# A change to a kernel

A Trainium2 kernel in raw Bass. Each change is traced through the code before it is run; then its result is given, and at the end why.

## The inputs

From the reference program:

~~~python
D_MODEL = 1024
BATCH = 1
SEQ = 1024
DEPTH = 2
CHUNK = 64
CONV_W = 4
EPS = 1e-6
F32 = jnp.float32
GDN_HEADS = 4
GDN_DK = 128
GDN_DV = 128
GDN_W = GDN_HEADS * GDN_DV
SSD_HEADS = 16
SSD_P = 64
SSD_N = 128
SSD_GROUPS = 2
SSD_W = SSD_HEADS * SSD_P
RET_HEADS = 4
RET_DK = 128
RET_DV = 128
RET_W = RET_HEADS * RET_DV
ROPE_BASE = 10000.0
MIX_W = GDN_W + SSD_W + RET_W
GDN_SIZES = [GDN_HEADS * GDN_DK, GDN_HEADS * GDN_DK, GDN_W, GDN_W, GDN_HEADS, GDN_HEADS]
SSD_SIZES = [SSD_W, SSD_GROUPS * SSD_N, SSD_GROUPS * SSD_N, SSD_W, SSD_HEADS]
RET_SIZES = [RET_HEADS * RET_DK, RET_HEADS * RET_DK, RET_W, RET_W]
IN_SIZES = GDN_SIZES + SSD_SIZES + RET_SIZES
N_IN = sum(IN_SIZES)
GDN_CONV_CH = 2 * GDN_HEADS * GDN_DK + GDN_W
SSD_CONV_CH = SSD_W + 2 * SSD_GROUPS * SSD_N
kernel_name = "hybrid_gdn_ssd_retention_parallel_groups"
_drawn_inputs = setup_inputs
def setup_inputs(seed: int = 0) -> dict:
    key = jax.random.key(seed)
    ks = jax.random.split(key, 16)
    nrm = jax.random.normal
    def inv_softplus_dt(k, shape):
        dt = jnp.exp(jax.random.uniform(k, shape, F32, np.log(1e-3), np.log(1e-1)))
        return dt + jnp.log(-jnp.expm1(-dt))
    return {
        "x": nrm(ks[0], (BATCH, SEQ, D_MODEL), F32),
        "pre_norm": 1.0 + 0.05 * nrm(ks[1], (DEPTH, D_MODEL), F32),
        "post_norm": 1.0 + 0.05 * nrm(ks[2], (DEPTH, D_MODEL), F32),
        "w_in": nrm(ks[3], (DEPTH, D_MODEL, N_IN), F32) * D_MODEL ** -0.5,
        "gdn_conv": nrm(ks[4], (DEPTH, CONV_W, GDN_CONV_CH), F32) * CONV_W ** -0.5,
        "gdn_A_log": jnp.log(jax.random.uniform(ks[5], (DEPTH, GDN_HEADS), F32, 1.0, 16.0)),
        "gdn_dt_bias": inv_softplus_dt(ks[6], (DEPTH, GDN_HEADS)),
        "gdn_norm": 1.0 + 0.05 * nrm(ks[7], (DEPTH, GDN_DV), F32),
        "ssd_conv": nrm(ks[8], (DEPTH, CONV_W, SSD_CONV_CH), F32) * CONV_W ** -0.5,
        "ssd_conv_b": 0.02 * nrm(ks[9], (DEPTH, SSD_CONV_CH), F32),
        "ssd_A_log": jnp.log(jax.random.uniform(ks[10], (DEPTH, SSD_HEADS), F32, 1.0, 16.0)),
        "ssd_dt_bias": inv_softplus_dt(ks[11], (DEPTH, SSD_HEADS)),
        "ssd_D": 1.0 + 0.1 * nrm(ks[12], (DEPTH, SSD_HEADS), F32),
        "ssd_norm": 1.0 + 0.05 * nrm(ks[13], (DEPTH, SSD_W), F32),
        "ret_norm": 1.0 + 0.05 * nrm(ks[14], (DEPTH, RET_DV), F32),
        "w_out": nrm(ks[15], (DEPTH, MIX_W, D_MODEL), F32) * MIX_W ** -0.5,
    }
def setup_inputs(seed=0):
    import zlib
    import numpy as np
    out = dict(_drawn_inputs(seed))
    spreads = {}
    factors = {'gdn_norm': 2.947, 'ret_norm': 3.054, 'ssd_conv_b': 3.076}
    for name, (base, spread) in spreads.items():
        noise = np.random.default_rng([zlib.crc32(name.encode()), seed]).standard_normal(out[name].shape)
        drawn = base * np.exp(spread * noise) if base else spread * noise
        out[name] = __import__('jax').numpy.asarray(drawn.astype(out[name].dtype))
    for name, factor in factors.items():
        out[name] = (out[name] * factor).astype(out[name].dtype)
    return out
~~~

## The kernel

This version passes the check below. Parts that the changes do not touch are left out, as marked.

~~~python
from contextlib import ExitStack
import numpy as np
import concourse.bass as bass
from concourse import mybir
ALU = mybir.AluOpType
ACT = mybir.ActivationFunctionType
F32 = mybir.dt.float32
F32R = mybir.dt.float32r
P = 128
D, SEQ, DEPTH = 1024, 1024, 2
HALF = 512
NT = HALF // P
KD = D // P
PARTS = DEPTH * SEQ // HALF
EPS = 1e-6
GH, SH, RH = 4, 16, 4
# ... lines 17 to 20 left out
NSM = GH + NDEC
LEVELS = 7
TAPS = 4
GROUPS = 4
PC = 256
N_GDN_PC, N_GZ, N_BC, N_SZ, N_SX, N_RET = 6, 2, 2, 2, 2, 8
PIECES = ([("gz", 0)] + [("gdn", i) for i in range(4)] + [("gz", 1)] + [("gdn", i) for i in range(4, N_GDN_PC)]
# ... lines 28 to 31 left out
W_RING = 2
Q = KD
SBUF = 224 * 1024 - 1
UNITS = D // PC
SLOTS = 2
MIX_BANKS = (2, 3, 4, 5, 6)
LAM = [1.0 - 2.0 ** (-5.0 - h) for h in range(RH)]
C_ID, C_UP, C_LOW, C_ONE, C_LEV = 0, 128, 256, 384, 512
# ... lines 40 to 45 left out
C_END = C_ZERO + 4
# ... lines 47 to 50 left out
def constants():
# ... lines 52 to 55 left out
    c[:, C_LOW:C_LOW + P] = r[:, None] > r[None, :]
    c[:, C_ONE:C_ONE + P] = 1.0
# ... lines 58 to 64 stand in the diff
        c[:, C_QD + h * P:C_QD + (h + 1) * P] = (lam ** (r + 1.0))[None, :]
        c[:, C_KD + h] = lam ** (P - 1.0 - r) * DK ** -0.5
    c[:, C_LEV:C_LEV + P] *= -1.0
    c[:, C_PW:C_PW + 8] = -0.5
    c[:, C_PW2:C_PW2 + 8] = np.repeat([0.5, -0.5], 4)
    half = DK // 2
# ... lines 71 to 107 left out
def front_steps():
# ... lines 109 to 119 left out
    for p in range(PARTS):
        for i, piece in enumerate(PIECES):
            for half in range(2):
                last = p + 1 < PARTS and (i, half) == (len(PIECES) - 1, 1)
                needs = list(frees(p, i, half))
# ... lines 125 to 129 left out
                if p and (i, half) == (0, 0):
                    add(("norm", p, 2), ("rescale", p, 2), *needs)
                if i == len(PIECES) - 2 and p + 1 < PARTS:
# ... lines 133 to 139 stand in the diff
                        add(("scale", p + 1, 2 + (q > 3)))
                    if p and (i, half, q) == (0, 0, 1):
                        add(("norm", p, 3), ("rescale", p, 3))
# ... lines 143 to 148 left out
                if (i, half) == (0, 1):
                    add(("small", p))
    return out
def make_plan():
# ... lines 153 to 159 stand in the diff
        if shared:
            clock["port"] = begin + work - 100
        return clock[engine] + 60
    def act(work, *after, table=None):
        if table and table != clock["table"]:
# ... lines 165 to 170 stand in the diff
        if k == "proj":
# ... lines 172 to 178 stand in the diff
        if k == "norm":
            return [("normed", p, r[0])]
# ... lines 181 to 186 left out
        if k in ("gdn_decay", "gdn_turn"):
            return [("small2", p) if k == "gdn_decay" else ("silu", 24 * p + 3 * r[0] + 2)]
# ... lines 189 to 195 stand in the diff
            return [("state", p, r[0], r[1] - 1), ("kq", p, r[0])] if r[1] else [("kq", p, r[0])]
        if k == "gdn_v":
            return [("resid", p, *r), ("xt", p, r[0], LEVELS), ("vb", p, r[0])]
# ... lines 199 to 222 left out
        if k in ("ssd_norm2", "ssd_norm3"):
            return [(k, p, r[0])]
# ... lines 225 to 231 stand in the diff
            return [("ret_qk", p, r[0])]
        if k == "ret_o":
# ... lines 234 to 240 left out
        return []
    def play(step):
# ... lines 243 to 249 stand in the diff
        def mark(name, time):
            at[name] = time
# ... lines 252 to 259 left out
        elif k == "norm":
            mark("n", pe(8 * TURN))
# ... lines 262 to 268 stand in the diff
        elif k == "small":
            mark("n", pe(24 * 233))
# ... lines 271 to 279 left out
        elif k == "proj":
            i, half, q = r
            n = len(PIECES) * p + i
            end = pe(SLICE)
# ... lines 284 to 287 left out
            was, clock["conv"] = clock.get("conv"), None
# ... lines 289 to 295 stand in the diff
                mark(("begun", 24 * p + m), act(650))
                clock["conv"] = 24 * p + m
# ... lines 298 to 321 left out
        elif k == "gdn_gram":
            mark("n", pe(8 * LINE))
# ... lines 324 to 331 stand in the diff
            mark("n", pe(4 * TURN))
            mark(("x", p, r[0], 1), act(560, "n"))
            mark(("xt", p, r[0], 1), 0)
            mark(("vb", p, r[0]), dve(900, "rstd"))
# ... lines 336 to 348 stand in the diff
            mark(("x", p, h, lv + 1) if lv < LEVELS - 1 else ("xt", p, h, LEVELS), dve(640, "n"))
        elif k == "gdn_s":
# ... lines 351 to 365 left out
        elif k in ("gdn_fin2", "ret_fin2"):
# ... lines 367 to 435 left out
        elif k == "final":
# ... lines 437 to 449 stand in the diff
        for chain, s in side_steps(step):
            sides[chain].append(s)
        if step[0] == "mix_turn":
            outs.extend(("out", *step[1:3], u, tp) for u in range(UNITS) for tp in range(NT // 2))
    def known(step):
        k, p = step[:2]
        r = step[2:]
        need = {"gdn_turn": lambda: half_after(p, AT["gdn", (3 * r[0] + 2) // 2], (3 * r[0] + 2) % 2),
                "gdn_decay": lambda: ("small2", p),
                "gdn_p": lambda: ("gdn_fin1", p, r[0] - 1) if r[1] == 1 and r[0] else None,
                "gdn_fin1": lambda: ("proj", p, AT["gz", r[0] // 2], 1, Q - 1),
                "bc_turn": lambda: half_after(p, AT["bc", N_BC - 1], 1),
                "x_turn": lambda: half_after(p, AT["sx", r[0], N_SX - 1], 1),
                "ssd_l": lambda: ("gdn_fin1", p, GH - 1),
                "ssd_y": lambda: ("ssd_mask", p, *r),
                "mix_turn": lambda: (("gdn_fin3", p, GH - 1), ("ssd_norm3", p, 0), ("ssd_norm3", p, 1), ("ret_fin3", p, RH - 1))[r[0]],
                "ret_turn": lambda: ("proj", p, AT["ret", 2 * r[0] + 1], 1, Q - 1),
                "ret_o": lambda: ("ret_fin3", p, r[0] - 1) if r[0] and not r[1] else None}.get(k)
        need = need and need()
        if k == "ssd_y" and ("proj", p, AT["sz", r[0], N_SZ - 1], 1, Q - 1) not in done:
            return False
        if k == "x_turn" and r[0] == 0 and ("gdn_fin1", p, GH - 1) not in done:
            return False
        if k == "ret_turn" and r[0] == 0 and ("ssd_norm3", p, SG - 1) not in done:
# ... lines 474 to 480 stand in the diff
        ready = [q[0] for q in sides.values() if q and known(q[0])]
        side = min(ready, key=due) if ready else None
# ... lines 483 to 489 left out
        step = mix[mix_at] if mix_at < len(mix) and known(mix[mix_at]) else None
# ... lines 491 to 493 left out
            continue
# ... lines 495 to 516 stand in the diff
LATE = 99999
# ... lines 518 to 524 stand in the diff
        return 10 * p + (2 * PIECES[i][1] + half) // 3
    if kind == "sx":
# ... lines 527 to 537 left out
def gate_of(p, i):
    kind = PIECES[i][0]
# ... lines 540 to 553 left out
def bank_uses(step):
    k = step[0]
    if k == "norm":
        return [("mix", (*step, j)) for j in range(2)]
    if k in ("small", "small_turn", "small2", "gdn_decay", "gdn_x0", "gdn_xx", "gdn_v"):
        return [("mix", step)]
    if k == "gdn_p":
        return [("mix", step)] + [("mix", (*step, "t"))] * (step[3] > 1)
    if k == "proj":
        return [("proj", step[:4])] if step[4] == 0 else []
    if k == "out":
        return [("mix", step)]
    if k == "gdn_turn":
        return [("mix", (*step, j)) for j in "kqv"]
    if k == "gdn_s":
        return [] if no_state(step) else [("mix", (*step, j)) for j in "kq"]
    if k == "gdn_gram":
        return [("mix", (*step, j)) for j in range(2)]
    if k == "gdn_o":
        return ([("o", ("gdn_oo", *step[1:3]))] if step[3] == 0 else []) + [("mix", step)]
    if k == "mix_turn":
        return [("mix", (*step, t)) for t in range(NT)]
    if k == "bc_turn":
        return [("mix", (*step, j)) for j in range(2)]
    if k == "x_turn":
        return [("mix", (*step, c)) for c in range(NT)]
    if k == "ssd_l":
        return [("mix", (*step, j)) for j in range(2)]
    if k == "ssd_y":
        return [("mix", (*step, j)) for j in "zyw"]
    if k == "ret_turn":
        return [("mix", (*step, j)) for j in "qk"]
    if k == "ret_s":
        return [("mix", step)]
    if k == "ret_o":
        return ([("o", ("ret_oo", *step[1:3]))] if step[3] == 0 else []) + [("mix", step)]
    return []
def hybrid_kernel(nc, x, w_in, w_small, w_out, cons, rope, pars, rows, post_norm, out):
# ... lines 592 to 594 left out
    for s in plan:
        for pool, tag in bank_uses(s):
            banks = pools[pool]
            bank_of[tag] = banks[counts[pool] % len(banks)]
# ... lines 599 to 604 stand in the diff
        def sem(name):
            return ctx.enter_context(nc.semaphore(name))
        ps = ctx.enter_context(nc.psum_tensor("ps", [P, 8, 512], F32))
        at = -(-(SBUF - nc.sbuf_bytes_remaining) // 32) * 32
        sb("weights", W_RING * KD * PC + 2 * 4 * PC)
        wr = nc.alloc_sbuf_tensor_at("w_loaded", [P, W_RING, KD * PC], F32, offset=at)
        w_lo = nc.alloc_sbuf_tensor_at("w_low", [P, W_RING, KD * PC], F32R, offset=at)
# ... lines 612 to 614 left out
        con = sb("con", C_END)
        par = sb("par", DEPTH, Q_END)
        row = sb("row", DEPTH, R_END)
# ... lines 618 to 624 stand in the diff
        bc = sb("bc", 4, HALF)
        xfin, post = sb("xfin", D), sb("post", D)
# ... lines 627 to 648 left out
        X, XT, PP, bT0, kr, kdc, vb, bT1, aT, att, qr = (wk[:, i] for i in range(11))
# ... lines 650 to 654 left out
        xt = flat[:, 1024:3072].rearrange("p (c n) -> p c n", c=NT)
# ... lines 656 to 663 left out
        small = flat[:, 3072:3072 + NT * NSM].rearrange("p (t n) -> p t n", t=NT)
        rot = sb("rot", 512)
# ... lines 666 to 672 stand in the diff
        x_stored = [sem(f"x_stored{t}") for t in range(NT)]
# ... lines 674 to 680 stand in the diff
                 "states_clear", "w_hi_ready", "w_lo_ready", "wsm_hi_ready", "wsm_lo_ready"]
        S = {n: sem(n) for n in names}
        ident = con[:, C_ID:C_ID + P]
        upper = con[:, C_UP:C_UP + P]
# ... lines 685 to 690 left out
        def bank4(tag, n=NT):
            return bank(tag).rearrange("p (c n) -> p c n", c=n)
        def wait_filled(eng, tag):
            eng.wait_ge(filled[bank_of[tag]], use_of[tag] + 1)
        def wait_emptied(eng, tag):
            eng.wait_ge(emptied[bank_of[tag]], use_of[tag] + 1)
        def empty(ins, tag):
            ins.then_inc(emptied[bank_of[tag]], 1)
        def over_rows(a, n=NT):
            return a.unsqueeze(1).broadcast_to([P, n, a.shape[1]])
        def over_cols(a, m=P):
            return a.unsqueeze(2).broadcast_to([P, a.shape[1], m])
        def mtile(p, i, half):
            kind = PIECES[i][0]
# ... lines 705 to 716 left out
        where = {s: i for i, s in enumerate(plan)}
        units, loads = [], []
# ... lines 719 to 725 left out
        for n, u in enumerate(units):
            loads.append((where[unit_use(units[n - 2])] if n >= 2 else -1, n, u))
        for n in range(PARTS * len(PIECES)):
# ... lines 729 to 734 stand in the diff
            if p and t < 2:
                release.append(where["ssd_y", p - 1, SG - 1, NT - 1])
# ... lines 737 to 749 left out
        def slot_wait(eng, n):
# ... lines 751 to 753 left out
            if r[0] == "gdn_gram":
                wait_filled(eng, (*r, 1))
                eng.wait_ge(S["gdn_kq"], GH * r[1] + r[2] + 1)
# ... lines 757 to 767 left out
        def _(sp):
            for _, n, key in loads:
                kind, p = key[:2]
                if kind == "x":
                    if n >= 2:
                        wait_filled(sp, ("norm", (n - 2) // NT, (n - 2) % NT, 1))
                    if p and key[2] < 2:
                        wait_filled(sp, ("ssd_y", p - 1, SG - 1, NT - 1, "w"))
                    if p >= 2:
                        sp.wait_ge(x_stored[key[2]], 16 * (p - 1))
                    sp.dma_start(xin[:, n % 2, :], x_rows(p, key[2])).then_inc(x_in[n % 2], 16)
                elif kind == "rest":
                    if key[2]:
                        sp.wait_ge(S["f_done"], n)
                    elif p:
                        sp.wait_ge(S["f_done"], n)
                    sp.dma_start(xfin[:], x_rows(p, key[2])).then_inc(xf_in, 16)
                elif kind == "post":
                    if p:
                        sp.wait_ge(S["f_done"], NT * p)
                    sp.dma_start(post[:], post_norm[p // 2].partition_broadcast(P)).then_inc(post_in, 16)
                elif kind == "rope":
                    if p:
                        sp.wait_ge(S["ret_sum"], 2 * RH * p)
                    sp.dma_start(rp[:], rope[p % 2]).then_inc(rope_in, 16)
                elif kind == "store":
                    t = key[2]
                    sp.wait_ge(S["f_done"], NT * p + t + 1)
                    r = (p % 2) * HALF + t * P
                    sp.dma_start((x1 if p < 2 else out)[r:r + P, :], acc[:, t, :]).then_inc(x_stored[t], 16)
# ... lines 798 to 804 stand in the diff
                    if kind == "small":
                        sp.dma_start(wo[:, n % 2, 0:KD * NSM], w_small[p // 2].rearrange("p k n -> p (k n)")).then_inc(wo_in[n % 2], 16)
                    else:
                        sp.dma_start(wo[:, n % 2, :], w_out[p // 2, key[2], key[3]]).then_inc(wo_in[n % 2], 16)
            for t in range(NT):
                sp.wait_ge(x_stored[t], 16 * PARTS)
# ... lines 811 to 817 left out
        def _(pe):
            last_use = {}
            def opened(tag):
                if use_of[tag]:
                    pe.wait_ge(emptied[bank_of[tag]], use_of[tag])
# ... lines 823 to 825 left out
            def mm(o, a, b, start=True, stop=True):
                return nc.tensor.matmul(o, a, b, start=start, stop=stop)
# ... lines 828 to 830 left out
            for s in plan:
# ... lines 832 to 850 left out
                elif k == "small_turn":
                    wait_emptied(pe, ("small", p))
# ... lines 853 to 863 left out
                elif k == "proj":
# ... lines 865 to 875 left out
                    v, k0 = divmod(2 * q, KD)
# ... lines 877 to 883 stand in the diff
                            if wide:
                                i = mm(b, wp[:, kk, half * P:(half + 1) * P], hp[:, kk, :], st, sp_)
# ... lines 886 to 901 left out
                elif k == "gdn_decay":
                    h = s[2]
                    wait_emptied(pe, ("small2", p))
# ... lines 905 to 908 left out
                elif k == "gdn_turn":
                    h = s[2]
                    n = 10 * p + h
                    pe.wait_ge(S["silu_done"], 24 * p + 3 * h + 3)
# ... lines 913 to 929 left out
                elif k == "gdn_x0":
                    h = s[2]
                    pe.wait_ge(S["gdn_xt"], GH * p + h + 1)
                    b = opened(s)
                    for c in range(NT):
                        i = turn(b[:, c * P:(c + 1) * P], XT[:, c, :])
                    close(i, s)
# ... lines 937 to 946 stand in the diff
                        b = opened(tag)
# ... lines 948 to 950 left out
                elif k == "gdn_xx":
                    h, lv = s[2], s[3]
                    wait_emptied(pe, ("gdn_p", p, h, lv))
                    if lv > 1:
                        wait_emptied(pe, ("gdn_p", p, h, lv, "t"))
# ... lines 956 to 962 left out
                elif k == "gdn_s" and not no_state(s):
# ... lines 964 to 966 left out
                    pe.wait_ge(S["gdn_kq"], GH * p + h + 1)
# ... lines 968 to 1098 left out
        def _(dve):
# ... lines 1100 to 1119 left out
            for s in plan:
                k, p = s[0], s[1]
                l, first_half = p // 2, p % 2 == 0
                if k == "norm":
                    t = s[2]
                    for j in range(2):
                        tag = (*s, j)
                        wait_filled(dve, tag)
                        cols = slice(t * P, (t + 1) * P)
# ... lines 1129 to 1159 left out
                elif k == "proj":
                    i, half, q = s[2], s[3], s[4]
                    tag = s[:4]
                    if conv_at is not None:
# ... lines 1164 to 1167 left out
                        j, odd = divmod(q - 1, 2)
# ... lines 1169 to 1206 left out
                elif k == "gdn_decay":
# ... lines 1208 to 1211 left out
                    ts(et[:, h], et[:, h], 0.0, None, ALU.min).then_inc(S["gdn_diff"], 1)
                elif k == "gdn_turn":
# ... lines 1214 to 1216 left out
                    if n:
                        dve.wait_ge(S["gdn_rstd"], n)
                    dve.wait_ge(S["gdn_k_squares"], n + 1)
# ... lines 1220 to 1223 left out
                    wait_emptied(dve, ("small2", p))
# ... lines 1225 to 1230 left out
                    ts(gss[:, 4:8], gss[:, 4:8], EPS, None, ALU.add).then_inc(S["gdn_sums"], 1)
                    tag = (*s, "k")
                    empty(tt(kdc, bank4(tag), over_cols(dec[:, 1, :, h]), ALU.mult), tag)
                elif k == "gdn_gram":
                    h = s[2]
                    n = GH * p + h
                    own = sc[:, n % 2]
# ... lines 1238 to 1245 stand in the diff
                    wait_emptied(dve, tag)
                    chain(tt(XT, aT, over_rows(con[:, C_LEV:C_LEV + P]), ALU.mult))
                    tt(XT, XT, over_rows(ident), ALU.add).then_inc(S["gdn_xt"], 1)
# ... lines 1249 to 1251 left out
                elif k == "gdn_x0":
# ... lines 1253 to 1255 left out
                    dve.wait_ge(S["gdn_rstd"], n + 1)
# ... lines 1257 to 1261 left out
                elif k == "gdn_xx":
                    h, lv = s[2], s[3]
                    wait_filled(dve, s)
                    if lv < LEVELS - 1:
                        wait_emptied(dve, ("gdn_x0", p, h) if lv == 1 else ("gdn_xx", p, h, lv - 1))
                        empty(tt(X, X, bank4(s), ALU.subtract), s)
# ... lines 1268 to 1277 stand in the diff
                        chain(nc.vector.memset(oq[:, c, :], 0.0))
                    else:
# ... lines 1280 to 1298 left out
                elif k == "gdn_fin1":
# ... lines 1300 to 1302 left out
                    wait_emptied(dve, ("gdn_s", p, h, NT - 1, "q"))
# ... lines 1304 to 1448 left out
        def _(act):
            A = nc.scalar.activation
# ... lines 1451 to 1461 left out
            act.dma_start(con[:], cons).then_inc(loaded, 16)
# ... lines 1463 to 1466 left out
            A(nega[:], row[:, :, R_A:R_A + NDEC], ACT.Exp).then_inc(S["nega_ready"], 1)
            for s in plan:
                k, p = s[0], s[1]
                l, first_half = p // 2, p % 2 == 0
                if k == "scale":
# ... lines 1472 to 1475 left out
                    A(junk[:].rearrange("p a b -> p (a b)"), xin[:, n % 2, :], ACT.Square, accum_out=xss[:, 2 * (n % 2):2 * (n % 2) + 1]).then_inc(S["x_squares"], 1)
                elif k == "rescale":
                    n = NT * p + s[2]
                    act.wait_ge(S["x_rstd"], n + 1)
                    A(xin[:, n % 2, :], xin[:, n % 2, :], ACT.Copy, scale=xrs[:, n % 2:n % 2 + 1]).then_inc(S["x_normed"], 1)
# ... lines 1481 to 1483 left out
                elif k == "small_turn":
                    act.wait_ge(S["sm_abs"], p + 1)
                    A(sm_t[:, 1, :], sm_t[:, 5, :], ACT.Exp, scale=-1.0).then_inc(S["sm_exp"], 1)
                    A(beta[:], small[:, :, 0:GH], ACT.Exp, scale=-1.0).then_inc(S["sm_beta_exp"], 1)
# ... lines 1488 to 1496 stand in the diff
                    loaded_unit(act, ("small", p))
                    w, _, hi = wsm_parts(p)
                    A(hi, w, ACT.Copy).then_inc(S["wsm_hi_ready"], 1)
# ... lines 1500 to 1503 left out
                elif k == "proj" and s[4] == Q - 1:
# ... lines 1505 to 1507 left out
                    kind = PIECES[i][0]
# ... lines 1509 to 1511 left out
                    if mt:
                        n, m, dst = mt
                        if n >= 2:
                            act.wait_ge(S["conv_done"], (TAPS - 1) * (n - 1))
# ... lines 1516 to 1544 left out
                    if silu_of is not None:
                        n, was = silu_of
                        act.wait_ge(S["conv_done"], (TAPS - 1) * (n + 1))
                        A(was, was, ACT.Silu).then_inc(S["silu_done"], 1)
                elif k == "gdn_decay":
                    act.wait_ge(S["gdn_diff"], GH * p + s[2] + 1)
                    A(et[:, s[2]], et[:, s[2]], ACT.Exp).then_inc(S["gdn_exp"], 1)
                elif k == "gdn_turn":
# ... lines 1553 to 1557 left out
                    A(junk[:, 1, :], bank(tag), ACT.Square).then_inc(S["gdn_k_squares"], 1)
                    tag = (*s, "q")
                    wait_filled(act, tag)
                    empty(A(junk[:, 0, :], bank(tag), ACT.Square), tag)
# ... lines 1562 to 1573 stand in the diff
                    wait_filled(act, tag)
                    empty(A(oq[:, c, :], bank(tag)[:, 0:P], ACT.Copy, scale=dec[:, 0, c, h:h + 1]), tag)
                elif k == "gdn_fin1":
# ... lines 1577 to 1580 left out
                    A(fjunk[:], oq.rearrange("p c n -> p (c n)"), ACT.Square).then_inc(S["o_squares"], 1)
                elif k == "ret_fin1":
# ... lines 1583 to 1586 left out
                    A(fjunk[:], bank(oo), ACT.Square).then_inc(S["o_squares"], 1)
# ... lines 1588 to 1592 left out
                elif k == "x_turn":
                    g = s[2]
                    if g == 0:
                        act.wait_ge(S["o_gated"], GH * (p + 1))
                        act.wait_ge(S["o_squares"], 8 * p + GH)
# ... lines 1598 to 1627 left out
                elif k == "ret_turn":
# ... lines 1629 to 1637 left out
                    A(rkd, v[:, :, 1, :], ACT.Copy, scale=con[:, C_KD + h:C_KD + h + 1]).then_inc(S["ret_kd"], 1)
                elif k == "squares":
# ... lines 1640 to 1645 left out
                    A(junk[:].rearrange("p a b -> p (a b)"), acc[:, t, :], ACT.Square, accum_out=fss[:, t:t + 1]).then_inc(S["f_squares"], 1)
        @block.gpsimd
        def _(pool):
            tt, ts = nc.gpsimd.tensor_tensor, nc.gpsimd.tensor_scalar
            n_step = [0]
            def chain(ins):
# ... lines 1652 to 1660 stand in the diff
                if k == "scale":
                    n = NT * p + s[2]
# ... lines 1663 to 1668 left out
                elif k == "gdn_decay":
                    h = s[2]
                    pool.wait_ge(S["gdn_exp"], GH * p + h + 1)
                    tt(et[:, h], et[:, h], over_rows(upper), ALU.mult).then_inc(S["gdn_et"], 1)
                elif k == "gdn_turn":
                    n = GH * p + s[2]
                    pool.wait_ge(S["gdn_sums"], n + 1)
                    if n:
                        wait_emptied(pool, ("gdn_turn", (n - 1) // GH, (n - 1) % GH, "v"))
# ... lines 1678 to 1686 stand in the diff
                        wait_filled(pool, ("ret_o", p - 1, RH - 1, NT - 1))
                    pool.wait_ge(S["silu_done"], 24 * p + 3 * h + 3)
# ... lines 1689 to 1697 stand in the diff
                    if n:
# ... lines 1699 to 1726 left out
                elif k == "squares":
# ... lines 1728 to 1731 left out
                    if p:
                        pool.wait_ge(S["f_done"], n - NT + 1)
# ... lines 1734 to 1740 stand in the diff
                elif k == "split_small":
                    pool.wait_ge(S["wsm_hi_ready"], p + 1)
                    w, lo, hi = wsm_parts(p)
                    tt(lo, w, hi, ALU.subtract).then_inc(S["wsm_lo_ready"], 1)
def kernel(**inputs):
# ... lines 1746 to 1749 left out
    at = np.cumsum([0, 512, 512, 512, 512, 4, 4, 1024, 256, 256, 1024, 16, 512, 512, 512, 512])
# ... lines 1751 to 1753 left out
    cols = [gz[:, :, :PC]] + heads[:8] + [gz[:, :, PC:]] + heads[8:] + [sB, sC]
# ... lines 1755 to 1787 left out
~~~

## The check

Each version is built for the chip and then run in the instruction-level simulator with its race detector on. The run must end, and the outputs must be finite and agree with the reference within bounds. A version can fail by a data race, a semaphore race, a deadlock, NaN or inf, wrong values, a read of memory that it has not written, or a refusal by the build. The simulator fills memory that was never written with NaN and refuses most reads of bytes that still belong to an earlier tile.

## Change 1, to the kernel above

~~~diff
--- before.py
+++ after.py
@@ -58,7 +58,8 @@
     for k in range(LEVELS):
         b = 1 << k
         same = (r[:, None] // (2 * b)) == (r[None, :] // (2 * b))
-        c[:, C_LEV + k * P:C_LEV + (k + 1) * P] = same & (r[:, None] // b % 2 == 0) & (r[None, :] // b % 2 == 1)
+        upper = same & (r[:, None] // b % 2 == 0) & (r[None, :] // b % 2 == 1)
+        c[:, C_LEV + k * P:C_LEV + (k + 1) * P] = upper.T if k else upper
     for h, lam in enumerate(LAM):
         rel = (r[None, :] - r[:, None]).astype(np.float64)
         c[:, C_DM + h * P:C_DM + (h + 1) * P] = np.where(rel >= 0, lam ** np.maximum(rel, 0), 0.0) * DK ** -0.5
@@ -133,7 +134,7 @@
                     add(("scale", p + 1, half), ("ssd_y", p, SG - 1, NT - 1), *([("final", p - 1, NT - 1)] if p else []))
                 for q in range(Q):
                     j, odd = divmod(Q * half + q - SPLIT_FROM, 2)
-                    if 0 <= j < 4 and not odd and (p, i) != (PARTS - 1, len(PIECES) - 1):
+                    if 0 <= j < 4 and not odd and (p + (i == len(PIECES) - 1)) % 2 == 0 and (p, i) != (PARTS - 1, len(PIECES) - 1):
                         add(("split", *((p, i + 1) if i + 1 < len(PIECES) else (p + 1, 0)), j))
                     add(("proj", p, i, half, q), *needs)
                     if last and q in (3, Q - 1):
@@ -153,7 +154,7 @@
     mix = [s for p in range(PARTS) for s in mixing_steps(p)]
     front = front_steps()
     plan, at, outs, tail = [], {}, [], []
-    clock = {"pe": 0, "act": 0, "dve": 0, "pool": 0, "port": 0, "table": None}
+    clock = {"pe": 0, "act": 0, "dve": 0, "pool": 0, "port": 0, "dma": 0, "table": None}
     def run(engine, work, *after, shared=False):
         begin = max([clock[engine], clock["port"] if shared else 0] + [at.get(e, 0) for e in after])
         clock[engine] = begin + work
@@ -165,6 +166,11 @@
             clock["table"] = table
             work += TABLE
         return run("act", work, *after)
+    def dma(work, *after):
+        return run("dma", work, *after) + 1700
+    def load_piece(n, after=()):
+        for half in range(2):
+            at["w_in", n, half] = dma(MB if n // len(PIECES) % 2 else MB // 2, *after)
     def needs(step):
         k, p = step[:2]
         r = step[2:]
@@ -172,7 +178,7 @@
             n, half, q = len(PIECES) * p + r[0], r[1], r[2]
             wide = PIECES[r[0]][0] in ("gdn", "bc", "sx")
             kk = q if wide else 2 * q % KD
-            out = [("w_lo", n, kk // 2)] if half == 0 else []
+            out = [("w_in", n, kk // 4) if p % 2 else ("w_lo", n, kk // 2)] if half == 0 else []
             if q == 0:
                 out += [("bank", 2 * n + half - 2)] + ([("hT", p, 2 * half + 1)] if r[0] == 0 else [])
             return out
@@ -189,7 +195,7 @@
         if k == "gdn_x0":
             return [("xt", p, r[0])]
         if k == "gdn_p":
-            return [("x", p, *r), ("mask", p, *r)]
+            return [("x", p, *r)]
         if k == "gdn_xx":
             return [("pp", p, *r), ("xt", p, *r)]
         if k == "gdn_s":
@@ -225,7 +231,7 @@
         if k == "rescale":
             return [("sr", p, r[0])]
         if k == "split":
-            return [("w_in", len(PIECES) * p + r[0])]
+            return [("w_in", len(PIECES) * p + r[0], r[1] // 2)]
         if k == "ret_turn":
             return [("rot", p, r[0])]
         if k == "ret_s":
@@ -243,7 +249,7 @@
         k, p = step[:2]
         r = step[2:]
         after = needs(step)
-        pe = lambda w: run("pe", w, *after)
+        pe = lambda w: run("pe", w, *after, "banks")
         dve = lambda w, *e: run("dve", w, *e)
         both = lambda w, *e: run("dve", w, *e, shared=True)
         pool = lambda w, *e: run("pool", w, *e, shared=True)
@@ -262,7 +268,7 @@
             mark(("hT", p, r[0]), dve(3400, "n"))
         elif k == "split":
             n, j = len(PIECES) * p + r[0], r[1]
-            mark(("w_hi", n, j), act(620, ("w_in", n)))
+            mark(("w_hi", n, j), act(620, ("w_in", n, j // 2)))
             mark(("w_lo", n, j), pool(1290, ("w_hi", n, j)))
         elif k == "split_small":
             mark("wsm", pool(600, ))
@@ -289,7 +295,9 @@
             kind = PIECES[i][0]
             mark("n", end + 160)
             if half == 1:
-                mark(("w_in", n + W_RING), end + 5000)
+                load_piece(n + W_RING, ("n", ))
+            elif p % 2 == 0:
+                dma(2 * MB, ("w_lo", n, 3))
             if kind in ("gdn", "bc", "sx"):
                 m = 2 * PIECES[i][1] + half if kind == "gdn" else 12 + 2 * PIECES[i][1] + half if kind == "bc" else 16 + 4 * PIECES[i][1] + 2 * PIECES[i][2] + half
                 mark(("bank", 2 * n + half), act(850, "n"))
@@ -324,8 +332,6 @@
             mark("a", dve(1100, "n", ("et", p, r[0])))
             mark("n", both(700, "a"))
             mark(("xt", p, r[0]), both(640, "n"))
-            for lv in (1, 2):
-                mark(("mask", p, r[0], lv), pool(1300, ("xt", p, r[0])))
             mark(("kq", p, r[0]), pool(1400))
             dve(640)
         elif k == "gdn_x0":
@@ -336,13 +342,11 @@
         elif k == "gdn_p":
             h, lv = r
             mark("n", pe(4 * LINE))
-            mark(("pp", p, h, lv), act(560, "n"))
+            mark(("pp", p, h, lv), dve(640, "n"))
             if lv > 1:
                 after = []
                 mark("n", pe(4 * TURN))
-                mark(("xt", p, h, lv), dve(640, "n"))
-            if lv + 2 < LEVELS:
-                mark(("mask", p, h, lv + 2), pool(1290, "n"))
+                mark(("xt", p, h, lv), act(560, "n"))
         elif k == "gdn_xx":
             h, lv = r
             mark("n", pe(4 * LINE))
@@ -437,13 +441,32 @@
             dve(1280, *after)
             both(1240)
             mark(("xf", p, r[0] + 1), clock["dve"] + 5500)
+    for n in range(W_RING):
+        load_piece(n)
     done, smalls = {("small", -1)}, -1
     sides = {k: [] for k in ("ssd", "fin", "norm", "post", "scale", "split")}
     turns = [("mix_turn", p, g) for p in range(PARTS) for g in range(GROUPS)]
+    held = []
+    def bank_due(step):
+        tags = [tag for pool, tag in bank_uses(step) if pool == "mix"]
+        times = []
+        for j, tag in enumerate(tags):
+            n = len(held) + j - len(MIX_BANKS)
+            if 0 <= n < len(held):
+                times.append(at.get(("emptied", held[n]), FAR) - 440 * j)
+        return max(times, default=0)
     def emit(step):
         plan.append(step)
+        at["banks"] = bank_due(step)
         play(step)
         done.add(step)
+        for pool, tag in bank_uses(step):
+            if pool == "mix":
+                held.append(tag)
+                if (step[0], tag[-1]) != ("gdn_turn", "v"):
+                    at["emptied", tag] = clock["act" if emptied_by_act(step, tag) else "dve"] + 60
+        if step[0] == "gdn_x0":
+            at["emptied", ("gdn_turn", *step[1:], "v")] = clock["dve"] + 60
         if step[0] == "split_small":
             nonlocal smalls
             smalls = step[1]
@@ -474,7 +497,7 @@
             return False
         return need is None or need in done
     def due(step):
-        return max([at.get(e, 0) for e in needs(step)], default=0)
+        return max([at.get(e, 0) for e in needs(step)] + [bank_due(step)])
     mix_at = front_at = apart = 0
     while mix_at < len(mix) or front_at < len(front) or outs or turns or any(sides.values()):
         now = clock["pe"]
@@ -495,22 +518,28 @@
         front_needs = [n for n in front[front_at][1] if n not in done] if front_at < len(front) else [None]
         wait = due(step) - now if step else OUT_WAIT + 1
         late = not front_needs and due(front[front_at][0]) > now + LATE
-        stuck = any(n and n[0] != "rescale" for n in front_needs) or front_at == len(front)
-        if outs and ("small", smalls) in done and (late or stuck or wait > OUT_WAIT and apart >= APART):
+        stuck = any(n and n[0] not in ("split", "rescale") for n in front_needs) or front_at == len(front)
+        unit = outs[0] if outs and ("small", smalls) in done else None
+        if unit and due(unit) <= now + NEAR and (late or stuck or wait > OUT_WAIT and apart >= APART):
             emit(outs.pop(0))
             apart = 0
-        elif not front_needs:
+        elif not front_needs and (not late or not (step or unit)):
             apart += front[front_at][0][0] == "proj"
             emit(front[front_at][0])
             front_at += 1
-        elif front_needs[0] and front_needs[0][0] in ("split", "rescale"):
+        elif front_needs and front_needs[0] and front_needs[0][0] in ("split", "rescale"):
             chain = sides["split" if front_needs[0][0] == "split" else "scale"]
             emit(chain.pop(0))
         else:
-            later = [x for x in (step, side, *turns[:1]) if x and known(x)]
+            later = [x for x in (step, side, unit, *turns[:1], *([] if front_needs else [front[front_at][0]])) if x and known(x)]
+            later = [due(x) for x in later if due(x) < FAR]
             assert later, (mix[mix_at:mix_at + 1], front[front_at:front_at + 1], front_needs)
-            clock["pe"] = max(now + 1, min(due(x) for x in later))
+            clock["pe"] = max(now + 1, min(later))
     return plan
+def emptied_by_act(step, tag):
+    k = step[0]
+    return (k in ("small", "small2", "gdn_x0", "x_turn") or k == "gdn_p" and tag != step
+            or (k, tag[-1]) in (("gdn_turn", "q"), ("gdn_s", "q"), ("bc_turn", 0), ("ret_turn", "k")))
 def half_after(p, i, half):
     return ("proj", p, i + half, 1 - half, Q - 1)
 OUT_WAIT = 1500
@@ -518,7 +547,14 @@
 SPLIT_FROM = 6
 APART = 20
 NEAR = 150
-SLICE, LINE, TURN, UNIT, TABLE = 705, 224, 109, 16 * 216, 1283
+FAR = 1e12
+SLICE, LINE, TURN, UNIT, TABLE, MB = 705, 224, 109, 16 * 216, 1283, 3200
+def split_no(n):
+    return n - len(PIECES) * ((n // len(PIECES) + 1) // 2)
+def loads_done(n):
+    return sum(32 if m // len(PIECES) % 2 else 16 for m in range(n % W_RING, n + 1, W_RING))
+def kept_done(n):
+    return sum(32 for m in range(n % W_RING, n + 1, W_RING) if m // len(PIECES) % 2 == 0)
 def slot_of(p, i, half):
     kind = PIECES[i][0]
     if kind == "gdn":
@@ -599,6 +635,7 @@
             use_of[tag] = counts[pool] // len(banks)
             counts[pool] += 1
     x1 = nc.dram_tensor("x_mid", (SEQ, D), F32, kind="Internal").ap()
+    w_split = nc.dram_tensor("w_split", (len(PIECES), 2, P, KD * PC), F32, kind="Internal").ap()
     with ExitStack() as ctx:
         def sb(name, *shape, dtype=F32):
             return ctx.enter_context(nc.sbuf_tensor(name, [P, *shape], dtype))
@@ -618,7 +655,10 @@
         nega = sb("nega", DEPTH, NDEC)
         rp = sb("rp", ROPE)
         hT_hi, hT_lo = sb("hT_hi", KD, HALF, dtype=F32R), sb("hT_lo", KD, HALF, dtype=F32R)
-        w_hi = sb("w_hi", W_RING, KD * PC, dtype=F32R)
+        at = -(-(SBUF - nc.sbuf_bytes_remaining) // 32) * 32
+        sb("weights_high", W_RING * KD * PC)
+        w_hi = nc.alloc_sbuf_tensor_at("w_hi", [P, W_RING, KD * PC], F32R, offset=at)
+        w_hi_f = nc.alloc_sbuf_tensor_at("w_hi_plain", [P, W_RING, KD * PC], F32, offset=at)
         raw = sb("raw", 2, 3 + HALF)
         halo = sb("halo", 24, 3)
         slot = sb("slot", SLOTS, 4 * HALF)
@@ -666,7 +706,8 @@
         filled = [sem(f"filled{b}") for b in range(8)]
         emptied = [sem(f"emptied{b}") for b in range(8)]
         loaded = sem("consts_loaded")
-        w_in_sem = [sem(f"piece_loaded{i}") for i in range(W_RING)]
+        w_in_sem = [[sem(f"piece_loaded{i}_{j}") for j in range(2)] for i in range(W_RING)]
+        w_kept = [sem(f"piece_kept{i}") for i in range(W_RING)]
         wo_in = [sem(f"unit_loaded{i}") for i in range(2)]
         x_in = [sem(f"x_loaded{i}") for i in range(2)]
         xf_in = sem("xf_loaded")
@@ -674,7 +715,7 @@
         rope_in, post_in = sem("rope_loaded"), sem("post_loaded")
         act_step, dve_step, pool_step = sem("act_step"), sem("dve_step"), sem("pool_step")
         names = ["nega_ready", "x_squares", "x_rstd", "x_normed", "sm_abs", "sm_exp", "sm_beta_exp", "sm_decays",
-                 "conv_begun", "conv_done", "silu_done", "gdn_k_squares", "gdn_sums", "gdn_rstd", "gdn_diff", "gdn_exp", "gdn_et", "gdn_masks", "gdn_xt", "gdn_kq", "o_gated",
+                 "conv_begun", "conv_done", "silu_done", "gdn_k_squares", "gdn_sums", "gdn_rstd", "gdn_diff", "gdn_exp", "gdn_et", "gdn_xt", "gdn_kq", "o_gated",
                  "gdn_used", "o_squares", "o_mean", "o_rstd", "o_mixed", "ssd_diff", "ssd_exp", "ssd_lg", "ssd_xdt", "ssd_xw", "ssd_xd",
                  "ssd_state", "ssd_ygated", "ssd_squares", "ssd_chunk_squares", "ssd_mean", "ssd_rstd", "ssd_mixed", "ret_rot", "ret_sum", "ret_kd",
                  "gdn_state", "ret_state", "f_squares", "f_rstd", "f_done",
@@ -729,6 +770,8 @@
             p, i = divmod(n, len(PIECES))
             release = ("proj", *divmod(n - W_RING, len(PIECES)), 1, Q - 1)
             loads.append((where[release] if n >= W_RING else -2, n, ("in", p, i)))
+            if p % 2 == 0:
+                loads.append((where["proj", p, i, 0, Q - 1], n, ("keep", p, i)))
         for n in range(PARTS * NT):
             p, t = divmod(n, NT)
             release = [where["norm", (n - 2) // NT, (n - 2) % NT]] if n >= 2 else [-3]
@@ -798,7 +841,18 @@
                 elif kind == "in":
                     if n >= W_RING:
                         wait_filled(sp, ("proj", *divmod(n - W_RING, len(PIECES)), 1))
-                    sp.dma_start(wr[:, n % W_RING, :], w_in[p // 2, key[2]]).then_inc(w_in_sem[n % W_RING], 16)
+                        sp.wait_ge(w_kept[n % W_RING], kept_done(n - W_RING))
+                    for j in range(2):
+                        cols = slice(j * KD * PC // 2, (j + 1) * KD * PC // 2)
+                        if p % 2 == 0:
+                            sp.dma_start(wr[:, n % W_RING, cols], w_in[p // 2, key[2]][:, cols]).then_inc(w_in_sem[n % W_RING][j], 16)
+                        else:
+                            sp.dma_start(w_hi_f[:, n % W_RING, cols], w_split[key[2], 0][:, cols]).then_inc(w_in_sem[n % W_RING][j], 16)
+                            sp.dma_start(wr[:, n % W_RING, cols], w_split[key[2], 1][:, cols]).then_inc(w_in_sem[n % W_RING][j], 16)
+                elif kind == "keep":
+                    sp.wait_ge(S["w_lo_ready"], 4 * split_no(n) + 4)
+                    sp.dma_start(w_split[key[2], 0], w_hi_f[:, n % W_RING, :]).then_inc(w_kept[n % W_RING], 16)
+                    sp.dma_start(w_split[key[2], 1], wr[:, n % W_RING, :]).then_inc(w_kept[n % W_RING], 16)
                 else:
                     if n >= 2:
                         wait_filled(sp, unit_use(units[n - 2]))
@@ -877,7 +931,10 @@
                     t = 2 * half + v
                     for kk in ((q,) if wide else (k0, k0 + 1)):
                         if half == 0 and kk % 2 == 0 and (wide or v == 0):
-                            pe.wait_ge(S["w_lo_ready"], 4 * n + kk // 2 + 1)
+                            if p % 2 == 0:
+                                pe.wait_ge(S["w_lo_ready"], 4 * split_no(n) + kk // 2 + 1)
+                            elif kk % 4 == 0:
+                                pe.wait_ge(w_in_sem[n % W_RING][kk // 4], loads_done(n))
                         for hw, hh in ((0, 0), (1, 0), (0, 1)):
                             wp, hp = (lo if hw else hi), (hT_lo if hh else hT_hi)
                             st, sp_ = kk == 0 and not (hw or hh), kk == KD - 1 and hh == 1
@@ -937,10 +994,9 @@
                 elif k == "gdn_p":
                     h, lv = s[2], s[3]
                     wait_emptied(pe, ("gdn_x0", p, h) if lv == 1 else ("gdn_xx", p, h, lv - 1))
-                    pe.wait_ge(S["gdn_masks"], (LEVELS - 1) * (GH * p + h) + lv)
                     b = opened(s)
                     for c in range(NT):
-                        i = mm(b[:, c * P:(c + 1) * P], (bT0, bT1)[lv % 2][:, c, :], X[:, c, :])
+                        i = mm(b[:, c * P:(c + 1) * P], aT[:, c, :], X[:, c, :])
                     close(i, s)
                     if lv > 1:
                         tag = (*s, "t")
@@ -1238,8 +1294,6 @@
                     dve.wait_ge(S["gdn_et"], n + 1)
                     tag = (*s, 0)
                     wait_filled(dve, tag)
-                    if n:
-                        dve.wait_ge(S["gdn_masks"], (LEVELS - 1) * n)
                     for c in range(NT):
                         ins = stt(aT[:, c, :], bank4(tag)[:, c, :], own[:, 0, c:c + 1], et[:, h, c, :], ALU.mult, ALU.mult)
                     empty(ins, tag)
@@ -1268,10 +1322,13 @@
                     else:
                         wait_emptied(dve, ("gdn_p", p, h, lv, "t"))
                         empty(tt(XT, XT, bank4(s), ALU.subtract), s)
-                elif k == "gdn_p" and s[3] > 1:
-                    tag = (*s, "t")
-                    wait_filled(dve, tag)
-                    empty(nc.vector.tensor_copy(XT, bank4(tag)), tag)
+                elif k == "gdn_p":
+                    wait_filled(dve, s)
+                    if s[3] == 1 and s[2]:
+                        dve.wait_ge(S["o_gated"], GH * p + s[2])
+                        dve.wait_ge(S["o_squares"], 8 * p + s[2])
+                    mask = con[:, C_LEV + s[3] * P:C_LEV + (s[3] + 1) * P]
+                    empty(tt(PP, bank4(s), over_rows(mask), ALU.mult), s)
                 elif k == "gdn_s":
                     h, c = s[2:]
                     if no_state(s):
@@ -1488,9 +1545,11 @@
                 elif k == "split":
                     n, j = len(PIECES) * p + s[2], s[3]
                     if j == 0:
-                        act.wait_ge(w_in_sem[n % W_RING], 16 * (n // W_RING + 1))
+                        act.wait_ge(w_in_sem[n % W_RING][0], loads_done(n))
                         if n >= W_RING:
                             wait_filled(act, ("proj", *divmod(n - W_RING, len(PIECES)), 1))
+                    if j == 2:
+                        act.wait_ge(w_in_sem[n % W_RING][1], loads_done(n))
                     A(w_hi[:, n % W_RING, j * 512:(j + 1) * 512], wr[:, n % W_RING, j * 512:(j + 1) * 512], ACT.Copy)\
                         .then_inc(S["w_hi_ready"], 1)
                 elif k == "split_small":
@@ -1562,12 +1621,10 @@
                 elif k == "gdn_x0":
                     wait_filled(act, s)
                     empty(A(X, bank4(s), ACT.Copy), s)
-                elif k == "gdn_p":
-                    wait_filled(act, s)
-                    if s[3] == 1 and s[2]:
-                        act.wait_ge(S["o_gated"], GH * p + s[2])
-                        act.wait_ge(S["o_squares"], 8 * p + s[2])
-                    empty(A(PP, bank4(s), ACT.Copy), s)
+                elif k == "gdn_p" and s[3] > 1:
+                    tag = (*s, "t")
+                    wait_filled(act, tag)
+                    empty(A(XT, bank4(tag), ACT.Copy), tag)
                 elif k == "gdn_s" and not no_state(s):
                     h, c = s[2:]
                     tag = (*s, "q")
@@ -1652,9 +1709,6 @@
                 n_step[0] += 1
                 ins.then_inc(pool_step, 1)
                 pool.wait_ge(pool_step, n_step[0])
-            def mask_level(lv):
-                m = con[:, C_LEV + lv * P:C_LEV + (lv + 1) * P]
-                tt((bT0, bT1)[lv % 2], aT, over_rows(m), ALU.mult).then_inc(S["gdn_masks"], 1)
             pool.wait_ge(loaded, 16 * (1 + 2 * DEPTH))
             for s in plan:
                 k, p = s[0], s[1]
@@ -1678,9 +1732,6 @@
                     tt(rs[:, 0:8], gss[:, :], pw2, ALU.pow).then_inc(S["gdn_rstd"], 1)
                 elif k == "gdn_gram":
                     h = s[2]
-                    pool.wait_ge(S["gdn_xt"], GH * p + h + 1)
-                    mask_level(1)
-                    mask_level(2)
                     if h:
                         wait_filled(pool, ("gdn_s", p, h - 1, NT - 1, "q"))
                     elif p:
@@ -1689,9 +1740,6 @@
                     own = slot[:, (10 * p + h) % SLOTS, :]
                     nc.gpsimd.tensor_copy(kr.rearrange("p c n -> p (c n)"), own[:, HALF:2 * HALF])
                     nc.gpsimd.tensor_copy(qr.rearrange("p c n -> p (c n)"), own[:, 0:HALF]).then_inc(S["gdn_kq"], 1)
-                elif k == "gdn_p" and s[3] + 2 < LEVELS:
-                    wait_filled(pool, s)
-                    mask_level(s[3] + 2)
                 elif k in ("gdn_fin2", "ret_fin2"):
                     n = 8 * p + 4 * (k == "ret_fin2") + s[2]
                     pool.wait_ge(S["o_mean"], n + 1)
@@ -1734,7 +1782,7 @@
                     tt(frs[:, t:t + 1], fss[:, t:t + 1], pw[:, 0:1], ALU.pow).then_inc(S["f_rstd"], 1)
                 elif k == "split":
                     n, j = len(PIECES) * p + s[2], s[3]
-                    pool.wait_ge(S["w_hi_ready"], 4 * n + j + 1)
+                    pool.wait_ge(S["w_hi_ready"], 4 * split_no(n) + j + 1)
                     at = (slice(None), n % W_RING, slice(j * 512, (j + 1) * 512))
                     tt(w_lo[at], wr[at], w_hi[at], ALU.subtract)\
                         .then_inc(S["w_lo_ready"], 1)
~~~

### Trace

1. The diff, in order.
 - `constants`: levels 1 to 6 of `C_LEV` become lower-triangular (`upper.T`). Level 0 is unchanged.
 - `front_steps`: `split` is emitted only for pieces of even parts.
 - `make_plan`: adds DMA and bank-release times, `load_piece`, `held`, `bank_due`, `emptied_by_act` and new selection rules. These alter plan order only.
 - New helpers: `FAR`, `MB`, `split_no`, `loads_done`, `kept_done`.
 - Kernel: adds DRAM `w_split`. `w_hi` becomes an alias pair with `w_hi_f`. `w_in_sem` becomes [2][2], `w_kept[2]` is added, and `gdn_masks` goes.
 - SP: half-piece loads, loads from `w_split` in odd parts, and a new `keep` entry.
 - PE: `proj` waits on `w_in_sem` in odd parts. `gdn_p` reads `aT` instead of `bT0/bT1` and loses its mask wait.
 - DVE: the mask wait in `gdn_gram` goes, and `gdn_p` writes masked `PP`. ACT: `gdn_p` writes `XT`. Pool: masks and the `gdn_xt` wait go, and `split` counts change.

2. Constants and algebra. `mm` gives lhsT.T @ rhs, so the old PP was (aT⊙U).T X = (A⊙L)X with A = aT.T. The new PP is (A X)⊙L. Are they equal? At level lv, X is block diagonal with blocks b = 2^lv: after x0 the blocks are 2 wide, and lv=1 has b=2. For j in an even block, X[k,j] is nonzero only for k in that block, so (AX)[i,j] sums just the columns that the mask kept before. For lv=6, b=64, rows 64-127 and columns 0-63, the same argument holds. Level 0 stays upper for `tt(XT, aT, over_rows(con[:, C_LEV:C_LEV + P]))`, with its -1 factor. `et` is clamped at 0 before Exp, so the masked-out products are finite. Equal.

3. Counts. `PIECES` has gz 2, gdn 6, bc 2, sz 2×2, sx 2×2 and ret 8, that is 26, an even number, so piece i has the same ring slot in every part. `split_no`: n=0 gives 0, n=25 gives 25, n=52 gives 52-26=26, n=77 gives 51. Splits run for parts 0 and 2. The condition `(p + (i == len(PIECES) - 1)) % 2 == 0` emits the split of (2,0) at p=1, i=25 and none for (1,0). PE's part-2 wait is 4·26+1 = 105, after the 104 increments of part 0. The counts agree.

4. `w_in_sem`. An even part adds 16 per half and an odd part 32 (two DMAs). `loads_done(0)`=16, `loads_done(24)`=208, `loads_done(26)`=240, `loads_done(52)`=13·16+13·32+16=640, `loads_done(102)`=1248. Could the next load's increments fill an earlier count? Load n+2 is issued only after `wait_filled(sp, ("proj", ... n ..., 1))`, and PE has by then waited for load n. Each wait asks for the full sum of everything issued on its semaphore. PE waits on `[0]` at kk=0 and `[1]` at kk=4. For narrow pieces v==0 covers q=0..3, so kk=4 is met at q=2. Closed.

5. `keep` and SBUF reuse. It waits `w_lo_ready >= 4*split_no(n)+4`, after Pool wrote all four slices in place, then reads `w_hi_f` and `wr`. Is load n+2 able to overwrite these? SP first waits `kept_done(n)`: 32 for n=0, 416 for n=24. ACT's `w_hi` write at n=2 follows its `w_in_sem` wait, and that load followed the kept wait. Ordered. In odd parts the DMA writes `w_hi_f` after PE's `filled` for n-2, and PE had waited for the split or the load of n-2. ACT's split at n=52 waits for `filled` of 50 as well as load 52. Closed.

6. `w_split` in DRAM. Load 26 reads piece 0 after `kept_done(24)`=416 on slot 0, which includes keep 0; load 27 uses `kept_done(25)` likewise. Every later odd load waits for no less. Overwrite in part 2: keep 52 waits 108 on `w_lo_ready`, behind ACT's waits on both halves of load 52, whose sums contain load 26's 32. Loads 78 and 79 wait on 26 keeps per slot, 832. Layer 0 is kept for p=1, layer 1 for p=3, since `w_in[p // 2, ...]` changes at p=2. A DMA that reads what an earlier DMA on its queue wrote is not ordered by issue, and each dependence here has a semaphore.

7. Can SP's in-order queue stall on `keep`? Its position is `where["proj", p, i, 0, Q - 1]`. The splits of n stand before `proj n`, and load n+2 is released at half 1, later. Load n is earlier. Loads needed by steps ahead of the split have earlier release positions. The sort itself is left out. No cycle is seen.

8. Alias and dtype. `w_hi` (F32R) and `w_hi_f` (F32) share offset and size, as `wr` and `w_lo` do. All DMAs are F32 to F32, so HWDGE makes no cast. ACT still rounds into `w_hi` and Pool into `w_lo`; the copies preserve bits. The reservation stays 2·2048 floats, and semaphores grow by three.

9. PE reads `aT` in `gdn_p`. The writer is DVE's `stt`; XT is then built from it and `gdn_xt` incremented, which PE awaited in `gdn_x0`. Next head's overwrite: DVE awaited `filled` of `gdn_p` lv=6 with the new `wait_filled(dve, s)`, before the next gram. That replaces the dropped mask wait. `aT` is a slice of the same `wk` as `bT0`, so its dtype is that of the old operand.

10. DVE writes `PP`. PE's `gdn_xx` at lv-1 read it, and DVE had waited for that step's `filled`. The `o_gated` and `o_squares` waits moved to DVE: might DVE wait for its own later increment? The gating lines are left out. `known` demands `gdn_fin1` of head h-1 before lv=1, and ties `fin1` to the gz projection; `x_turn` waits `GH * (p + 1)` with only `fin1` required. These place gating in `fin1`, already passed. For h=0, p≥1, older users of the region are covered: ACT through `emptied` of x0 and PE's `filled`, Pool through `gdn_rstd` n+1. The operand mix is one PSUM input, one SBUF input and SBUF output: legal.

11. ACT writes `XT` for lv>1 after `filled` of the "t" bank, which follows PE's previous `gdn_xx`. PE waits for `emptied` of both banks before the next `gdn_xx`, and DVE's last-level subtraction has `wait_emptied(dve, ("gdn_p", p, h, lv, "t"))`. DVE reads bank s and ACT another bank, since consecutive mix tags rotate over five.

12. Pool's dropped `gdn_xt` wait. The kr and qr copies still wait for `gdn_s` of h-1 (or the last `ret_o`), `silu_done`, and, from `gdn_turn`, `gdn_sums` n+1 from DVE. PE readers are covered by the first.

13. Plan builder. `gdn_turn`'s v bank gets its time only at `gdn_x0`. Sequence k,q,v,g0,g1,x0: with two extra mix banks between, x0 itself falls on v's bank and `bank_due` is `FAR`. Could `assert later` then fire? It depends on how many side banks fall there; the selection lines 483 to 493 are left out. The new `due(unit) <= now + NEAR` and `FAR` filter keep units out when a bank is not free, but nothing printed excludes exactly two. It stays open as a build-time risk.

14. Weighing. The algebra, counts, DRAM round trip and moved engine roles all close. The riskiest new access is the odd-part load from `w_split` into `w_hi_f`, closed by `sp.wait_ge(w_kept[n % W_RING], kept_done(n - W_RING))`. What remains is the planner's assertion and the unseen place of `o_gated`, either of which would stop the run. The forecast is a pass.

Verdict before the run: it passes the check (chance of passing: 82 in 100).

### Result

The version read memory that it had not written, or went out of bounds.

~~~text
RuntimeError: Attempt to read data for sbuf tensor w_hi_plain_54 (id: 20) accessed memory that's potentially conflicting with
  - w_hi_53 (line 660, 
~~~

## Trying a fix

The message, cut after "line 660,", refuses a read through `w_hi_plain_54` of bytes that belong to `w_hi_53`. In an even part ACT writes them through `w_hi`, and then `keep`, the only reader of `w_hi_f`, stores them. The change's `sp.dma_start(w_split[key[2], 0], w_hi_f[...])` sets it off. The next line slips alike: Pool wrote `w_lo`, `keep` reads `wr`. In odd parts the loads write `w_hi_f` and `wr`, while PE reads `w_hi` and `w_lo`. A repair must give each write and its readers one name. A float32r source stores without a cast. Per the Trainium skill's "DMA: Bandwidth & Descriptors", a float32r destination always casts, and only GpSimd issues casts. So the odd loads move to Pool, behind the same two waits, with semaphores of their own.

~~~diff
--- before.py
+++ after.py
@@ -553,5 +553,6 @@
     return n - len(PIECES) * ((n // len(PIECES) + 1) // 2)
 def loads_done(n):
-    return sum(32 if m // len(PIECES) % 2 else 16 for m in range(n % W_RING, n + 1, W_RING))
+    odd = n // len(PIECES) % 2
+    return sum(32 if odd else 16 for m in range(n % W_RING, n + 1, W_RING) if m // len(PIECES) % 2 == odd)
 def kept_done(n):
     return sum(32 for m in range(n % W_RING, n + 1, W_RING) if m // len(PIECES) % 2 == 0)
@@ -656,8 +657,5 @@
         rp = sb("rp", ROPE)
         hT_hi, hT_lo = sb("hT_hi", KD, HALF, dtype=F32R), sb("hT_lo", KD, HALF, dtype=F32R)
-        at = -(-(SBUF - nc.sbuf_bytes_remaining) // 32) * 32
-        sb("weights_high", W_RING * KD * PC)
-        w_hi = nc.alloc_sbuf_tensor_at("w_hi", [P, W_RING, KD * PC], F32R, offset=at)
-        w_hi_f = nc.alloc_sbuf_tensor_at("w_hi_plain", [P, W_RING, KD * PC], F32, offset=at)
+        w_hi = sb("w_hi", W_RING, KD * PC, dtype=F32R)
         raw = sb("raw", 2, 3 + HALF)
         halo = sb("halo", 24, 3)
@@ -709,4 +707,5 @@
         w_in_sem = [[sem(f"piece_loaded{i}_{j}") for j in range(2)] for i in range(W_RING)]
         w_kept = [sem(f"piece_kept{i}") for i in range(W_RING)]
+        w_back = [[sem(f"piece_back{i}_{j}") for j in range(2)] for i in range(W_RING)]
         wo_in = [sem(f"unit_loaded{i}") for i in range(2)]
         x_in = [sem(f"x_loaded{i}") for i in range(2)]
@@ -770,6 +769,6 @@
             p, i = divmod(n, len(PIECES))
             release = ("proj", *divmod(n - W_RING, len(PIECES)), 1, Q - 1)
-            loads.append((where[release] if n >= W_RING else -2, n, ("in", p, i)))
             if p % 2 == 0:
+                loads.append((where[release] if n >= W_RING else -2, n, ("in", p, i)))
                 loads.append((where["proj", p, i, 0, Q - 1], n, ("keep", p, i)))
         for n in range(PARTS * NT):
@@ -845,13 +844,9 @@
                     for j in range(2):
                         cols = slice(j * KD * PC // 2, (j + 1) * KD * PC // 2)
-                        if p % 2 == 0:
-                            sp.dma_start(wr[:, n % W_RING, cols], w_in[p // 2, key[2]][:, cols]).then_inc(w_in_sem[n % W_RING][j], 16)
-                        else:
-                            sp.dma_start(w_hi_f[:, n % W_RING, cols], w_split[key[2], 0][:, cols]).then_inc(w_in_sem[n % W_RING][j], 16)
-                            sp.dma_start(wr[:, n % W_RING, cols], w_split[key[2], 1][:, cols]).then_inc(w_in_sem[n % W_RING][j], 16)
+                        sp.dma_start(wr[:, n % W_RING, cols], w_in[p // 2, key[2]][:, cols]).then_inc(w_in_sem[n % W_RING][j], 16)
                 elif kind == "keep":
                     sp.wait_ge(S["w_lo_ready"], 4 * split_no(n) + 4)
-                    sp.dma_start(w_split[key[2], 0], w_hi_f[:, n % W_RING, :]).then_inc(w_kept[n % W_RING], 16)
-                    sp.dma_start(w_split[key[2], 1], wr[:, n % W_RING, :]).then_inc(w_kept[n % W_RING], 16)
+                    sp.dma_start(w_split[key[2], 0], w_hi[:, n % W_RING, :]).then_inc(w_kept[n % W_RING], 16)
+                    sp.dma_start(w_split[key[2], 1], w_lo[:, n % W_RING, :]).then_inc(w_kept[n % W_RING], 16)
                 else:
                     if n >= 2:
@@ -935,5 +930,5 @@
                                 pe.wait_ge(S["w_lo_ready"], 4 * split_no(n) + kk // 2 + 1)
                             elif kk % 4 == 0:
-                                pe.wait_ge(w_in_sem[n % W_RING][kk // 4], loads_done(n))
+                                pe.wait_ge(w_back[n % W_RING][kk // 4], loads_done(n))
                         for hw, hh in ((0, 0), (1, 0), (0, 1)):
                             wp, hp = (lo if hw else hi), (hT_lo if hh else hT_hi)
@@ -1713,4 +1708,13 @@
             for s in plan:
                 k, p = s[0], s[1]
+                if k == "proj" and s[3:] == (1, Q - 1):
+                    n = len(PIECES) * p + s[2] + W_RING
+                    if n // len(PIECES) % 2:
+                        wait_filled(pool, s[:4])
+                        pool.wait_ge(w_kept[n % W_RING], kept_done(n - W_RING))
+                        for j in range(2):
+                            cols = slice(j * KD * PC // 2, (j + 1) * KD * PC // 2)
+                            for part, dst in ((0, w_hi), (1, w_lo)):
+                                pool.dma_start(dst[:, n % W_RING, cols], w_split[n % len(PIECES), part][:, cols]).then_inc(w_back[n % W_RING][j], 16)
                 if k == "scale":
                     n = NT * p + s[2]
~~~

Every access now uses the name of the last writer, and `filled` plus `w_kept` still order each reuse. `w_back` counts 32 per odd load and `w_in_sem` 16 per even one, and `loads_done` follows both. The new risks are casting DMAs into float32r from Pool, their descriptor scratch, a Pool stall behind SP's `keep`, and four more semaphores. The planner and the moved roles in the heads are untested until the run gets past this refusal. A pass is somewhat likelier than not. Chance of passing: 60 in 100.

The patched version was refused by the build.

~~~text
ValueError: only gpsimd can initiate dmas that cast (dtypes that differ, or float32r to float32r), but attempted to cast in_=AP(tensor=SBTensorHandle(name='w_hi', shape=VecI64([128, 2, 2048]), dtype=dt.float32r, base_partition=0, manual_sbuf_range=None, manual_base_name=None, donated_from=None), offset=0, ap=[[4096, 128], [1, 2048]], const_val=None, runtime_checks=(), dep_tracking_offset=None) to out=AP(tensor=DRamTensorHandle(name='w_split', shape=VecI64([26, 2, 128, 2048]), dtype=dt.float32, base_partition=0, manual_sbuf_range=None, manual_base_name=None, donated_from=None), offset=0, ap=[[2048, 128], [1, 2048]], const_val=None, runtime_checks=(), dep_tracking_offset=None)
  line 1837, in kernel: hybrid_kernel(nc, *args, out)
  line 809, in hybrid_kernel: @block.sync
  line 849, in _: sp.dma_start(w_split[key[2], 0], w_hi[:, n % W_RING, :]).then_inc(w_kept[n % W_RING], 16)
~~~

### A second try, on top of the first

The run shows that the first patch fell short: it took a float32r source for a plain float32 one. The build now refuses `sp.dma_start(w_split[key[2], 0], w_hi[:, n % W_RING, :])`, at line 849, since `w_hi` is float32r and `w_split` is float32. Its text allows DMAs whose dtypes differ, or float32r to float32r, only from gpsimd. The store of `w_lo` after it has the same two dtypes. The refusal comes while SP's block is built, so it judges neither the simulated order nor Pool's loads. Both stores can leave from Pool and keep the names that ACT and Pool wrote. They go at the plan position of `keep`, ("proj", p, i, 0, Q - 1), with the same `w_lo_ready` wait and the same two increments of `w_kept`. SP loses the entry.

~~~diff
--- before.py
+++ after.py
@@ -771,5 +771,4 @@
             if p % 2 == 0:
                 loads.append((where[release] if n >= W_RING else -2, n, ("in", p, i)))
-                loads.append((where["proj", p, i, 0, Q - 1], n, ("keep", p, i)))
         for n in range(PARTS * NT):
             p, t = divmod(n, NT)
@@ -845,8 +844,4 @@
                         cols = slice(j * KD * PC // 2, (j + 1) * KD * PC // 2)
                         sp.dma_start(wr[:, n % W_RING, cols], w_in[p // 2, key[2]][:, cols]).then_inc(w_in_sem[n % W_RING][j], 16)
-                elif kind == "keep":
-                    sp.wait_ge(S["w_lo_ready"], 4 * split_no(n) + 4)
-                    sp.dma_start(w_split[key[2], 0], w_hi[:, n % W_RING, :]).then_inc(w_kept[n % W_RING], 16)
-                    sp.dma_start(w_split[key[2], 1], w_lo[:, n % W_RING, :]).then_inc(w_kept[n % W_RING], 16)
                 else:
                     if n >= 2:
@@ -1708,4 +1703,9 @@
             for s in plan:
                 k, p = s[0], s[1]
+                if k == "proj" and p % 2 == 0 and s[3:] == (0, Q - 1):
+                    n = len(PIECES) * p + s[2]
+                    pool.wait_ge(S["w_lo_ready"], 4 * split_no(n) + 4)
+                    for part, src in ((0, w_hi), (1, w_lo)):
+                        pool.dma_start(w_split[s[2], part], src[:, n % W_RING, :]).then_inc(w_kept[n % W_RING], 16)
                 if k == "proj" and s[3:] == (1, Q - 1):
                     n = len(PIECES) * p + s[2] + W_RING
~~~

No DMA from SP touches a float32r tensor any more, and Pool may issue the casts. Pool's splits precede the store in its own order, and its wait covers all four slices. SP's loads and Pool's loads still wait for `w_kept`, whose sums are unchanged, so every reuse stays ordered. Open are the simulator's handling of the float32r casts, the descriptor scratch, and the untested moves in the heads. A pass is likelier than not. Chance of passing: 66 in 100.

The patched version passed the check.

The run confirms that one name per write and read, with the casting DMAs issued from Pool, satisfies the build and the simulator; the patched version was not run on a chip. It removes the refused read and keeps the change's aim. Pool now waits in order for `filled` and `w_kept`, so its later work can no longer pass those waits. The first try's "A float32r source stores without a cast" is false: "only gpsimd can initiate dmas that cast". No run tested Pool's loads alone.

## Why change 1 failed

The deciding rule is the check's own: most reads, this DMA's among them, are refused when the bytes still belong to an earlier tile, and two tensors at one offset count as two even when every wait is in place. The `wr` alias passed before because each read used the last writer's name: ACT and Pool read `wr` after the DMA, and PE read `w_lo` after Pool.

The first try's run showed a second rule, hidden by the plain float32 alias. The build compares the dtypes of the two operands as they are passed to the DMA: a DMA with a float32r operand at either end counts as a cast and has to leave from gpsimd, even where the bits do not change.

At the refused read the address, the bytes and the wait on `w_lo_ready` were already right, so only the checker objects to it. The failing version stopped there, so no run tested its odd-part loads. The last patch stores and loads the same bytes under other names and from Pool. It quiets the check and mends no fault shown to exist on a chip.

The trace in hindsight. Step 8 drew too much from a true sentence: "`w_hi` (F32R) and `w_hi_f` (F32) share offset and size, as `wr` and `w_lo` do." It took a shared address for shared ownership and rested on the passing kernel's alias, without asking under which name each read's bytes were last written. Its remark that all DMAs are F32 to F32 held for the failing version, but only through the float32 names `w_hi_f` and `wr`. The patched version drops those names for the stores to `w_split` and the loads from it, and moves them to Pool.

Step 5 has the same gap. It proved the order ("after Pool wrote all four slices in place, then reads `w_hi_f` and `wr`") and closed, although Pool's slices were written as `w_lo`. Step 9 compared tensors for `aT`, but no step did so for the DMAs. Step 14 repeats the error: it says that the DRAM round trip closes and calls the odd-part load the riskiest access, while the refused access was the `keep` read. Its list of what remains, the planner's assertion and the place of `o_gated`, also leaves that read out, and its forecast of a pass was wrong.

Step 13's planner assertion did not fire, since the run reached a simulated read. The unseen place of `o_gated`, which step 14 also left open, did not stop the patched version.

To carry over. When a change adds a read or write through one of two tensors allocated at the same offset, list for each read the name of the last writer of those bytes, since correct order and equal addresses do not satisfy this checker. Before passing a float32r operand to a DMA, check which engine issues it: only gpsimd may.
